# A change to a kernel

A Trainium2 kernel in raw Bass for eight cores. Each change is traced through the code before it is run; then its result is given, and at the end why.

## The inputs

From the reference program:

~~~python
D_MODEL = 1024
BATCH = 8
SEQ = 2048
DEPTH = 1
DEC_BATCH = 128
DEC_SEQ = 8
PAST_LEN = 16384
PAGE_SIZE = 128
D_A = D_MODEL
D_B = D_MODEL
K_A = 3
K_B = 31
PLE_DIM = 256
EPS = 1e-6
LN_EPS = 1e-5
SPLITS = [D_A, 2 * D_A, 3 * D_A, 4 * D_A,
          4 * D_A + D_B, 4 * D_A + 2 * D_B, 4 * D_A + 3 * D_B,
          4 * D_A + 3 * D_B + D_MODEL]
D_IN = 4 * D_A + 3 * D_B + 2 * D_MODEL
kernel_name = "hybrid_shortconv_conformer_conv_decoder_step"
def setup_inputs(seed: int = 0) -> dict:
    key = jax.random.key(seed)
    ks = jax.random.split(key, 24)
    f32 = jnp.float32
    def nrm(k, shape, scale):
        return jax.random.normal(k, shape, f32) * scale
    return {
        "x_prompt": nrm(ks[0], (BATCH, SEQ, D_MODEL), 1.0),
        "x_sample": nrm(ks[1], (DEC_BATCH, DEC_SEQ, D_MODEL), 1.0),
        "state_conv_a": nrm(ks[2], (DEPTH, DEC_BATCH, K_A - 1, D_A), 1.0),
        "state_conv_b": nrm(ks[3], (DEPTH, DEC_BATCH, K_B - 1, D_B), 0.5),
        "p_prompt": nrm(ks[4], (DEPTH, BATCH, SEQ, PLE_DIM), 1.0),
        "p_sample": nrm(ks[5], (DEPTH, DEC_BATCH, DEC_SEQ, PLE_DIM), 1.0),
        "g_mix": 1.0 + nrm(ks[6], (DEPTH, D_MODEL), 0.02),
        "w_in": nrm(ks[7], (DEPTH, D_MODEL, D_IN), D_MODEL ** -0.5),
        "w_conv_a": nrm(ks[8], (DEPTH, K_A, D_A), K_A ** -0.5),
        "w_out_a": nrm(ks[9], (DEPTH, D_A, D_MODEL), D_A ** -0.5),
        "w_conv_b": nrm(ks[10], (DEPTH, K_B, D_B), K_B ** -0.5),
        "b_conv_b": nrm(ks[11], (DEPTH, D_B), 0.02),
        "ln_g": 1.0 + nrm(ks[12], (DEPTH, D_B), 0.02),
        "ln_b": nrm(ks[13], (DEPTH, D_B), 0.02),
        "w_out_b": nrm(ks[14], (DEPTH, D_B, D_MODEL), D_B ** -0.5),
        "w_o": nrm(ks[15], (DEPTH, D_MODEL, D_MODEL), D_MODEL ** -0.5),
        "w_pe": nrm(ks[16], (DEPTH, PLE_DIM, D_MODEL), PLE_DIM ** -0.5),
        "g_ple": 1.0 + nrm(ks[17], (DEPTH, D_MODEL), 0.02),
        "w_pg": nrm(ks[18], (DEPTH, D_MODEL, D_MODEL), D_MODEL ** -0.5),
        "g_final": 1.0 + nrm(ks[19], (D_MODEL,), 0.02),
    }
~~~

## The kernel

This version passes the check below. Parts that the changes do not touch are left out, as marked.

~~~python
import contextlib
import numpy as np
import concourse.bass as bass
import concourse.mybir as mybir
from concourse.bass_utils import run_bass_kernel_spmd
F32 = mybir.dt.float32
BF16 = mybir.dt.bfloat16
AF = mybir.ActivationFunctionType
ALU = mybir.AluOpType
D = 1024
NCH = 8
EPS = 1e-6
LN_EPS = 1e-5
NTOK = 2176
NTB = 1152
V_GMIX, V_GPLE, V_BCONV, V_LNG, V_LNB = 0, 8, 16, 24, 32
V_WCA = 40
NV = 64
BLOCKS = [
    dict(row0=0, t0=0, wb=288, pb=256),
    dict(row0=1152, t0=512, wb=512, pb=512),
]
NP = 512
# ... lines 24 to 35 stand in the diff
NTA = 5
BORDER = [7, 0, 1, 2, 3, 4, 5, 6]
# ... lines 38 to 48 left out
class Block:
    def __init__(self, bi):
        blk = BLOCKS[bi]
        self.bi, self.row0, self.wb, self.pb = bi, blk["row0"], blk["wb"], blk["pb"]
        self.sw = self.wb - self.pb
        self.U = NP // self.pb
        self.uw = 2 * self.wb
        self.n = self.U * self.wb
        self.N = 2 * self.n
        self.last = bi == len(BLOCKS) - 1
# ... lines 59 to 62 left out
    def pcols(self, a):
        return a[:, :, 0:self.pb]
    def scols(self, a):
        return a[:, :, self.pb:self.wb]
# ... lines 67 to 82 left out
class Queue:
    def __init__(self, e, sems, tally, done):
        self.e, self.sems, self.tally, self.done, self.seen = e, sems, tally, done, {}
    def wait_ge(self, *steps):
        for step in steps:
            if step is not None:
                sem, n = self.tally.value(step)
                if self.seen.get(sem, 0) < n:
                    self.seen[sem] = n
                    self.e.wait_ge(self.sems[sem], n)
    def inc(self, *steps):
        self.tally.mark(self.done, 1, steps)
        return self.sems[self.done], 1
    def landed(self, sem, *steps):
        self.tally.mark(sem, 16, steps)
        return self.sems[sem], 16
# ... lines 99 to 111 left out
class Steps:
    def __init__(self, q, tally):
        self.q, self.tally, self.left, self.used = q, tally, {}, []
    def nothing(self, *a, **k):
        pass
# ... lines 117 to 123 stand in the diff
    out_proj = out_res = out_turn = emb = emb_act = emb_act_half = emb_add = final_scale = last_add = last_scale = state_out = nothing
def walk(v):
    left, weights = v.left, v.tally.weights
# ... lines 127 to 129 left out
    def new(what):
# ... lines 131 to 137 left out
    def emptied(un, *steps):
        left["ps", un[1]] = left["ps", un[1] + 1] = steps
# ... lines 140 to 146 left out
    def wuse(nm, j, c0=0):
# ... lines 148 to 187 left out
    def stat(src, after, half=False, sink=None):
# ... lines 189 to 201 left out
    def do_block(B):
        bi, U, nt, last = B.bi, B.U, B.nt, B.last
        nxt = [] if last else blocks[bi + 1].tiles
        count["tmp"] = count["wdif"] = 0
        ntmp = TW // B.uw
        def talloc():
            return new("tmp") % ntmp
        def tleft(t, *steps):
            left["tmp", t] = steps
        def product8(un, t, u, sis=(0, 1), src="u"):
            for si in sis:
                v.product(B, un, t, src, u, si)
        def proj(t, u, src="u"):
# ... lines 215 to 217 left out
        def halves(t, src, u, un):
            for si in range(2):
                for q in range(2):
# ... lines 221 to 227 stand in the diff
        def mm(un):
            return "mm", un[0], 1
# ... lines 230 to 241 left out
        def glu(j, u, bv, bg):
# ... lines 243 to 247 left out
            emptied(bg, ("glu.t", B.bi, j, u))
        def conv(j):
            t = wuse("cv", j), wuse("cw", j)
            parts = [palloc()] + ([palloc()] if B.sw else [])
# ... lines 252 to 263 stand in the diff
            if j == 0:
                v.square_sum(B, j, p, None)
# ... lines 266 to 274 left out
        def layer_stats():
# ... lines 276 to 344 left out
        def weight_sums(c0, ja, jb):
            ca, cb = c0 if type(c0) is tuple else (c0, c0)
            ta, tb = wuse("in", ja, ca), wuse("in", jb, cb)
            i = new("wdif") % 2
            d = ("wx" if ca != cb else "wd", i)
            v.weight_sums(B, (c0, ja), ta, tb, d)
            gw[c0, ja] = ta, tb, d
        def seven(key, keep, evac, fill, mid, order=(1, 0)):
            ta, tb, d = gw.pop(key)
# ... lines 354 to 386 left out
        def seven_gates(c0, ja, jb, fill, mid):
            ga, gb = tget(c0 == 8 or ja == 7), tget(c0 == 8 or jb == 7)
            key = c0, ja
# ... lines 390 to 399 left out
        def glu_late(j):
            t = wuse("in", j, 5)
            bg = proj(t, 0)
            wfree(t, mm(bg))
            glu(j, 0, held2[j], bg)
# ... lines 405 to 412 stand in the diff
            bh, bc = proj(th, 0), proj(tc, 0)
            short_s(j, 0, bh, bc)
# ... lines 415 to 429 left out
            def mid(end):
# ... lines 431 to 447 left out
        def z_part(j, u):
# ... lines 449 to 453 left out
            hv = halves(t, "u", u, un)
# ... lines 455 to 472 left out
        tg, tah, ready = {}, {}, {}
# ... lines 474 to 722 left out
            short_chunk(1)
        for j in range(2, NCH):
# ... lines 725 to 734 stand in the diff
            if j < 5:
                v.half_sums(B, (0, 1, 3)[j - 2])
        flush(pend_taps)
        if bi:
            lru = [0, 2, 1, 3]
        else:
            flush(pend_sums)
            conv(6)
            c = count["pair"]
            lru = [pairs[(c + i) % 4] for i in range(4)]
# ... lines 745 to 755 stand in the diff
            tmp_to_pool(left, B, i)
        if not bi:
            pg = pool.pop([i for i, t in enumerate(pool) if not t[2]][-1])
# ... lines 759 to 763 left out
        assert U == 1 or 0 in o0
        use_pairs(*o0)
# ... lines 766 to 771 stand in the diff
        use_pairs(1)
        touch(1)
        layer_stats()
        weight_sums(7, 4, 5)
# ... lines 776 to 844 left out
        got = out_proj(1)
# ... lines 846 to 875 left out
    for B in blocks:
        do_block(B)
def tmp_to_pool(left, B, i):
    key = "own", (i // 2 if B.U == 2 else i)
    left[key] = left.get(key, ()) + left.get(("tmp", i), ())
def emit(nc, tally):
    def din(name, shape):
        return nc.dram_tensor(name, shape, F32, kind="ExternalInput").ap()
    def dout(name, shape):
        return nc.dram_tensor(name, shape, F32, kind="ExternalOutput").ap()
# ... lines 886 to 892 stand in the diff
    w_cv = din("w_cv", [NCH, 128, D])
    w_cw = din("w_cw", [NCH, 128, D])
    w_o = din("w_o", [D, D])
    w_pg = din("w_pg", [D, D])
    w_pe = din("w_pe", [256, D])
    vecs_d = din("vecs", [128, NV])
    gfin_d = din("gfin", [128, D])
    gmix_d = din("gmix", [128, D])
    y_d = dout("y", [NTOK, D])
# ... lines 902 to 912 stand in the diff
        idb = sb("idb", [128, 128], BF16)
        onesf = sb("onesf", [128, 32], F32)
        vecs = sb("vecs", [128, NV], F32)
        gfin = sb("gfin", [128, D], F32)
        mhalf = sb("mhalf", [128, 1], F32)
        epsb = sb("epsb", [128, 1], F32)
        hista = sb("hista", [128, NCH, 32], F32)
        halo_s = sb("halo_s", [128, NCH, 2], F32)
        uT = sb("uT", [128, NCH, NTB], BF16)
        yaT = sb("yaT", [128, NCH, NTB], BF16)
# ... lines 923 to 929 stand in the diff
        wpg_t = regb[:, 2 * D + 2 * NTB:(NCH + 2) * D + 2 * NTB].rearrange("p (k m) -> p k m", m=D)
        wpe_t = regb[:, 0:2 * D].rearrange("p (k m) -> p k m", m=D)
        pT = regb[:, 2 * D:2 * D + 2 * NTB].rearrange("p (q t) -> p q t", t=NTB)
# ... lines 933 to 943 stand in the diff
        xs = [xsa[:, D * i:D * i + D] for i in range(NXS)]
        xsh = [t.rearrange("p (h m) -> p h m", h=2) for t in xs]
        x0 = [xsh[i] if i < NXS else AB[i - NXS] if i < NXS + 4 else xsh[0] for i in range(9)]
        mis = sb("mis", [128, SEXT0 + 16 * (1 + NPOS)], BF16)
# ... lines 948 to 954 left out
        pgo = [t[:, 12 * HMAX:12 * HMAX + D] for t in (xsb, mis)]
# ... lines 956 to 958 left out
        tmp = sb("tmp", [128, TW], F32)
# ... lines 960 to 963 left out
        vkeeps = [sb(f"vkeep{i}", [128, 2, 64], F32)[:] for i in range(3)]
        skeep = sb("skeep", [128, NCH, 34], F32)
        ps = st.enter_context(nc.psum_tensor("ps", [128, 8, 512], F32))
        psb = ps.bitcast(BF16)
        sem = {nm: st.enter_context(nc.semaphore(nm)) for nm in SEMAPHORES}
        def pp(B, un):
            return ps[:, un[1]:un[1] + 2, 0:B.wb]
        def tmp_at(B, t):
            return tmp[:, B.uw * t:B.uw * t + B.uw]
# ... lines 973 to 984 left out
        def vcol(off, j=0):
            return vecs[:, off + j:off + j + 1]
# ... lines 987 to 990 left out
        def shifted(rows, w, step, n):
            return bass.AP(tensor=rows.tensor, offset=rows.offset, ap=[[NG * w, 32], [step, 4], [1, n]])
# ... lines 993 to 1016 left out
        class Tensor(Steps):
# ... lines 1018 to 1028 left out
            def product(self, B, un, t, src, u, si, part=None):
                q, b = self.q, un[1] + si
                ks = range(NCH) if part is None else range(4 * part, 4 * part + 4)
                c0 = B.uw * u + B.wb * si
# ... lines 1033 to 1036 left out
                if src == "u":
                    q.wait_ge(*[("uT", B.bi, i) for i in range(c0 // 128, (c0 + B.wb + 127) // 128)])
# ... lines 1039 to 1045 left out
            def conv(self, B, j, t, parts):
                q, bi, w_ = self.q, B.bi, [ring[i % NRING] for i in t]
                q.wait_ge(("w", t[0]), ("w", t[1]), ("R", bi, j))
                for i, un in enumerate(parts):
# ... lines 1050 to 1061 stand in the diff
                                                start=(st == 0), stop=(st == 1),
                                                tile_position=(0, 32 * cg), skip_group_check=True)
                    mm.then_inc(*q.inc(("cvr", bi, j, i), *([("cv", bi, j)] if i == len(parts) - 1 else [])))
            def layer_stats(self, B, un, lt):
                q, w = self.q, B.N // 4
                for i, (src, nm) in enumerate(((accs, "accs"), (accq, "accq"))):
                    q.wait_ge("onesf", (nm, B.bi, 7, 0), (nm, B.bi, 7, 1), *self.left.get(("ps", un[1] + i), ()))
# ... lines 1069 to 1073 left out
            def seven(self, B, at, p, b, wsrc, usrc, s, first):
                q, bi, wb = self.q, B.bi, B.wb
                c0 = wb * s
# ... lines 1077 to 1084 left out
                if usrc[0] == "u":
                    k0, c0 = usrc[1], c0 + B.n * usrc[2]
# ... lines 1087 to 1144 left out
        class Scalar(Steps):
            def begin(self):
                q = self.q
                q.e.dma_start(out=vecs[:], in_=vecs_d).then_inc(*q.landed("vecs", "vecs"))
                q.wait_ge("mhalf")
                q.e.activation(out=ssq[:, 63:64], in_=mhalf[:], func=AF.Square)
            def stat(self, k, src, after, half, sink):
                q = self.q
                of = {"x0": x0, "xs": xsh, "A": Abuf, "B": Bbuf}[src[0]][src[1]]
                to = junk if sink is None else xn[sink]
# ... lines 1155 to 1157 left out
                q.e.activation(out=h2(to), in_=of, func=AF.Square, accum_out=ssq[:, k:k + 1]).then_inc(*q.inc(("sq", k)))
            def scale_x0(self, i, k, act):
                q = self.q
                if act:
                    q.wait_ge(("x0", i), ("rsd", k), ("turned", i - 4))
                    q.e.activation(out=h2(xo[i % 4]), in_=x0[i], func=AF.Copy, scale=rsd[:, k:k + 1]) \
                        .then_inc(*q.inc(("xo", i)))
            def glu(self, B, j, u, bv, bg, t):
                q = self.q
# ... lines 1167 to 1193 stand in the diff
                if j == 0:
                    q.wait_ge(*self.left.get("accq", ()))
                    q.e.activation(out=accq[:, r0:r0 + B.n], in_=cbuf[:, j, r0:r0 + B.n], func=AF.Square) \
                        .then_inc(*q.inc(("accq", B.bi, 0, p)))
                    return
                to = tmp_at(B, t) if type(t) is int else tile(B, t)
                q.wait_ge(*self.left.get(("tmp", t) if type(t) is int else t[0:2], ()))
                q.e.activation(out=to[:, 0:B.n], in_=cbuf[:, j, r0:r0 + B.n], func=AF.Square) \
                    .then_inc(*q.inc(("cc", B.bi, j, p)))
            def layer_stats(self, B, un, lt):
                q, w, bi = self.q, B.N // 4, B.bi
                t = tile(B, lt)
                tm, tv, ts = t[:, 0:w], t[:, w:2 * w], t[:, 2 * w:4 * w]
                q.wait_ge(("ls", bi, 0), *self.left.get(lt[0:2], ()))
                q.e.activation(out=tm, in_=ps[:, un[1], 0:w], func=AF.Copy, scale=-1.0 / D).then_inc(*q.inc(("ln.m", bi)))
# ... lines 1209 to 1211 left out
                q.e.activation(out=tv, in_=tv, func=AF.Ln, bias=epsb[:, 0:1]).then_inc(*q.inc(("ln.l", bi)))
# ... lines 1213 to 1294 left out
            def last_add(self, B, ti, be, c):
                q = self.q
                for h in range(2):
                    q.wait_ge(("E", B.bi, ti, h), *self.left.get("junk", ()))
                    q.e.activation(out=junk[:, 512 * h:512 * h + 512], in_=Bbuf[ti % 2][:, h], func=AF.Square,
                                   scale=1.0 / 32, accum_out=ssq[:, c + h:c + h + 1]).then_inc(*q.inc(("sq", c + h)))
# ... lines 1301 to 1306 left out
        class Vector(Steps):
# ... lines 1308 to 1324 left out
            def turn(self, i, b):
                q = self.q
                q.wait_ge("vecs", ("turned", i))
                q.e.tensor_tensor(out=uT[:, :, 128 * i:128 * i + 128],
                                  in0=psb[:, b, :].rearrange("p (k t) -> p k t", t=128),
                                  in1=vecs[:, V_GMIX:V_GMIX + 8].unsqueeze(2).to_broadcast([128, NCH, 128]),
                                  op=ALU.mult).then_inc(*q.inc(("uT", 0, i)))
            def glu(self, B, j, u, bv, bg, t):
                q, gj, v = self.q, 8 * B.bi + j, j % 2
                tg, pv, keep = B.two(tmp_at(B, t)), pp(B, bv), vkeeps[j % 3]
                q.wait_ge(("mm", bv[0], 1), ("glu.t", B.bi, j, u))
# ... lines 1336 to 1344 stand in the diff
                                               op0=ALU.add, op1=ALU.mult)
# ... lines 1346 to 1354 stand in the diff
                if B.last:
                    one = q.e.scalar_tensor_tensor(
# ... lines 1357 to 1378 stand in the diff
                if j == 0:
                    return
                tq = (tmp_at(B, t) if type(t) is int else tile(B, t))[:, 0:B.n]
# ... lines 1382 to 1384 left out
                q.e.tensor_tensor(out=accs[:, cols], in0=cbuf[:, 0, cols] if j == 1 else accs[:, cols],
                                  in1=cbuf[:, j, cols], op=ALU.add).then_inc(*q.inc(("accs", bi, j, p)))
# ... lines 1387 to 1389 left out
            def layer_stats(self, B, un, lt):
# ... lines 1391 to 1393 left out
                q.e.scalar_tensor_tensor(out=tv, in0=ps[:, un[1] + 1, 0:w], scalar=1.0 / D, in1=tv,
                                         op0=ALU.mult, op1=ALU.subtract).then_inc(*q.inc(("ln.d", B.bi)))
            def short_s(self, B, j, u, bh, bc, t):
# ... lines 1397 to 1401 left out
                one = q.e.tensor_tensor(out=B.rows(sext[:, :, 1:1 + NPOS], u), in0=B.split(pc), in1=B.split(th), op=ALU.mult)
                if B.sw:
                    one = q.e.tensor_tensor(out=sexts[:, 32 + 64 * u:96 + 64 * u].rearrange("p (s n) -> p s n", s=2),
                                            in0=B.scols(pc), in1=B.scols(th), op=ALU.mult)
                one.then_inc(*q.inc(("s", B.bi, j, u)))
            def short_taps(self, B, j, u, t, has0):
# ... lines 1408 to 1413 left out
                parts = [[(k, p0, out(t2), src) for k, p0, out, src in taps(B, j, u)]]
# ... lines 1415 to 1417 left out
                for i, ops in enumerate(parts):
                    before = None
                    for k, p0, o, src in ops:
# ... lines 1421 to 1425 left out
                        one = q.e.tensor_scalar(out=o, in0=src, scalar1=wt[0], scalar2=None, op0=ALU.mult) if k == 0 else \
                            q.e.scalar_tensor_tensor(out=o, in0=src, scalar=wt[k], in1=o, op0=ALU.mult, op1=ALU.add)
                        one.then_inc(*q.inc((*name, i, k, p0), *([(*name, i, 2)] if (k, p0) == ops[-1][0:2] else [])))
            def short_gate(self, B, j, u, t, z):
                q = self.q
                q.wait_ge(("tp", B.bi, j, u, 1 if B.sw else 0, 2), ("z", B.bi, j, u), *self.left.get("yaT", ()))
                q.e.tensor_tensor(out=B.rng(yaT[:, j], u).rearrange("p (s n) -> p s n", s=2), in0=B.two(tmp_at(B, t)),
                                  in1=B.two(tmp_at(B, z)), op=ALU.mult).then_inc(*q.inc(("ya", B.bi, j, u)))
            def branch_z(self, B, j, u, bz, bb, t):
                q, tz = self.q, B.two(tmp_at(B, t))
                q.wait_ge(("mm", bb[0], 1), ("zs", B.bi, j, u))
                q.e.tensor_tensor(out=tz, in0=pp(B, bb), in1=tz, op=ALU.mult).then_inc(*q.inc(("z", B.bi, j, u)))
# ... lines 1438 to 1446 left out
            def weight_sums(self, B, key, ta, tb, d):
                q = self.q
                name = "gw", B.bi, *key
                d0, d1, d2 = dif[d[0]][d[1]]
# ... lines 1451 to 1457 stand in the diff
                q.e.tensor_tensor(out=W[:, 0:512], in0=W[:, 512:D], in1=W[:, 0:512], op=ALU.subtract) \
                    .then_inc(*q.inc((*name, 2)))
                q.wait_ge((*name, 1))
                q.e.tensor_tensor(out=d2, in0=A[:, 512:D], in1=d1, op=ALU.subtract).then_inc(*q.inc((*name, 3)))
            def seven_plus(self, B, at, n, to, b, kp):
                q, wb = self.q, B.wb
# ... lines 1464 to 1467 left out
            def seven_mul(self, B, at, h, tz, tv, src, step):
# ... lines 1469 to 1471 left out
                q.e.tensor_tensor(out=a, in0=tmp_at(B, tv)[:, 0:B.n] if src is None else ps[:, src, 0:B.wb], in1=a,
                                  op=ALU.mult).then_inc(*q.inc(("ev", *at, 1, h), *([("z", B.bi, at[2], 0)] if h else [])))
            def norm(self, B, j, u):
                q, c = self.q, B.rng(cbuf[:, j], u)
                q.wait_ge(("c", B.bi, j), ("ln", B.bi, u, 0))
                q.e.tensor_tensor(out=c, in0=c, in1=B.rng(accs, u), op=ALU.mult).then_inc(*q.inc(("n0", B.bi, j, u)))
# ... lines 1478 to 1550 left out
        class Pool(Steps):
# ... lines 1552 to 1556 left out
            def load_weight(self, t, key):
                q, k = self.q, t % NRING
                nm, c0, j = key
                src = w_in[c0 * NCH + j, :, :] if nm == "in" else {"oa": w_oa, "ob": w_ob, "cv": w_cv, "cw": w_cw}[nm][j, :, :]
                q.wait_ge(*self.left.get(("ring", k), ()))
                q.e.dma_start(out=ring[k][:, :], in_=src).then_inc(*q.landed(f"ring{k}", ("w", t)))
            def stat(self, k, src, after, half, sink):
                q, f = self.q, 4.0 if half else 1.0
                q.wait_ge(("sq", k))
                q.e.tensor_scalar(out=msq[:, k:k + 1], in0=ssq[:, k:k + 1], scalar1=f / D, scalar2=f * EPS,
                                  op0=ALU.mult, op1=ALU.add).then_inc(*q.inc(("msq", k)))
                q.wait_ge("mhalf", ("msq", k))
                q.e.tensor_tensor(out=rsd[:, k:k + 1], in0=msq[:, k:k + 1], in1=mhalf[:, 0:1], op=ALU.pow) \
                    .then_inc(*q.inc(("rsd", k)))
            def sample_hist(self, j):
# ... lines 1572 to 1588 stand in the diff
                q.wait_ge(("ln.m", B.bi), ("ln.r", B.bi))
                q.e.tensor_tensor(out=t[:, 3 * w:4 * w], in0=t[:, 0:w], in1=t[:, 2 * w:3 * w], op=ALU.mult) \
                    .then_inc(*q.inc(("ln.x", B.bi)))
            def short_in(self, B, j):
                q = self.q
                q.wait_ge(("keep", 0, j) if B.bi else "halo", *self.left.get("sext", ()))
                one = q.e.tensor_copy(out=sext[:, 6:8, 0:1], in_=halo_s[:, j, :].unsqueeze(2))
                if B.sw:
                    q.wait_ge("hista")
                    one = q.e.tensor_copy(out=sexts[:, 0:32], in_=hista[:, j, :])
                one.then_inc(*q.inc(("sx", B.bi, j)))
            def short_keep(self, B, j):
                q = self.q
                sk = skeep[:, j, :].rearrange("p (s w) -> p s w", s=2)
                to = sk[:, :, 0:1] if B.last else halo_s[:, j, :].unsqueeze(2)
                q.wait_ge(("s", B.bi, j, B.U - 1), ("sx", B.bi, j))
                one = q.e.tensor_copy(out=to, in_=sext[:, 6:8, NPOS:NPOS + 1])
                if B.sw:
                    one = q.e.tensor_copy(out=sk[:, :, 1:17], in_=sexts[:, 128:160].rearrange("p (s w) -> p s w", s=2))
                one.then_inc(*q.inc(("keep", B.bi, j)))
            def last_weight(self, B, nm, k):
                q = self.q
                to, src = {"wo": (wo_t, w_o), "wpe": (wpe_t, w_pe)}[nm]
# ... lines 1612 to 1632 left out
        class Sync(Steps):
            def x0_in(self, i):
                q = self.q
                sem_ = f"x0_{i}" if i < NXS + 4 else "xs0"
                q.e.dma_start(out=x0[i], in_=h2(x_d[128 * i:128 * i + 128, :])).then_inc(*q.landed(sem_, ("x0", i)))
            def begin(self):
# ... lines 1639 to 1642 left out
                q.e.dma_start(out=hista[:], in_=sa_d).then_inc(*q.landed("hista", "hista"))
# ... lines 1644 to 1646 left out
            def load_x(self, u, slot, row):
                q = self.q
                q.wait_ge(*self.left.get(("xs", slot), ()))
# ... lines 1650 to 1678 stand in the diff
                q.wait_ge(("ln.x", bi))
                q.e.dma_start(out=lnd[bi].rearrange("q (g w) -> g q w", g=4),
                              in_=tile(B, lt)[0:128:32, 2 * w:4 * w].rearrange("p (q w) -> p q w", q=2)) \
                    .then_inc(*q.landed("lnw", ("lnw", bi)))
                q.wait_ge(("lnw", bi))
                for u in range(B.U):
                    for i, dst in enumerate((accs, accq)):
                        q.e.dma_start(out=B.rng(dst, u),
                                      in_=lnd[bi][i:i + 1, B.uw * u:B.uw * u + B.uw].to_broadcast([128, B.uw])) \
                            .then_inc(*q.landed(f"ln{i}{u}", ("ln", bi, u, i)))
            def gate_weight_in(self, k):
# ... lines 1690 to 1694 left out
                q.e.dma_start(out=gate_in(PG, k), in_=w_pg[128 * k:128 * k + 128, :]) \
                    .then_inc(*q.landed(f"pgs{k % 2}", ("pgs", k)))
# ... lines 1697 to 1706 left out
            def load_gfin(self):
                q = self.q
                q.wait_ge(("pgm", 6))
                q.e.dma_start(out=gfin[:], in_=gfin_d).then_inc(*q.landed("gfin", "gfin"))
            def load_gmix(self, B, gm):
                q = self.q
                q.wait_ge(*self.left.get(gm[0:2], ()))
                q.e.dma_start(out=tile(B, gm)[:, 0:D], in_=gmix_d).then_inc(*q.landed("gmix", "gmix"))
            def transpose_next(self, B, what, ti, to):
                q, i = self.q, ti % 2
                if what == "uT":
                    q.wait_ge(("xn", ti))
                    q.e.dma_start_transpose(out=uT[:, :, 128 * ti:128 * ti + 128], in_=xn[i]) \
                        .then_inc(*q.landed(f"tr{i}", ("uT", 1, ti)))
                else:
                    q.wait_ge(("xb", B.bi, ti, 1), *self.left.get(("u2", i), ()))
                    q.e.dma_start_transpose(out=u2Ts[i][:], in_=xb[i]).then_inc(*q.landed(f"u2{i}", ("u2T", B.bi, ti)))
            def final_scale(self, B, ti, k):
                q, row0 = self.q, B.tiles[ti]
                q.wait_ge(("D", B.bi, ti))
                q.e.dma_start(out=h2(y_d[row0:row0 + 128, :]), in_=Bbuf[ti % 2]) \
# ... lines 1728 to 1734 stand in the diff
                q.e.dma_start(out=sk_d, in_=skeep[:]).then_inc(*q.landed("sk", "sk"))
            def last_scale(self, B, ti, c):
                q, row0 = self.q, B.tiles[ti]
                q.wait_ge(("lg", 0))
                q.e.dma_start(out=y_d[row0:row0 + 128, 0:512], in_=Bbuf[ti % 2][:, 0]).then_inc(*q.landed("yl0", ("yl", 0)))
            def end(self):
                n0, n1 = ntiles
                self.q.wait_ge(("yl", 0), ("yl", 1), "sk", "hist", *[("ko", 8 + j) for j in range(5, 8)],
# ... lines 1743 to 1757 left out
        def _(e):
            sp = Sync(Queue(e, sem, tally, "sp_done"), tally)
            walk(sp)
            sp.end()
# ... lines 1762 to 1768 stand in the diff
           g_mix, w_in, w_conv_a, w_out_a, w_conv_b, b_conv_b, ln_g, ln_b,
           w_out_b, w_o, w_pe, g_ple, w_pg, g_final):
    f = lambda a: np.ascontiguousarray(np.asarray(a, dtype=np.float32))
# ... lines 1772 to 1787 left out
    for st, sh, pi, po in np.ndindex(2, 4, 8, 8):
# ... lines 1789 to 1799 left out
    gord = (128 * np.arange(8)[:, None] + np.arange(128).reshape(NG, 4).T.reshape(1, 128)).reshape(D)
# ... lines 1801 to 1803 left out
    ginv = np.argsort(gord)
# ... lines 1805 to 1809 left out
    for c in range(NC):
# ... lines 1811 to 1814 left out
        m["x"] = np.concatenate([x_prompt[c], xs_], axis=0)[rows]
        m["pT"] = np.ascontiguousarray(np.concatenate([p_prompt[0, c], ps_], axis=0)[rows].T).reshape(2, 128, NTOK)
        sa = state_conv_a[0, s0:s0 + 16]
# ... lines 1818 to 1824 stand in the diff
    res = run_bass_kernel_spmd(_CACHE["nc"], in_maps, core_ids=list(range(NC)))
    R = res.results
    yo = [R[c]["y"][inv] for c in range(NC)]
# ... lines 1828 to 1830 left out
    def sk(c):
        return R[c]["sk"].transpose(1, 0, 2).reshape(D, 2, 17)
    nca_p = np.stack([sk(c)[:, :, 0].T for c in range(NC)], axis=0)[None]
# ... lines 1834 to 1840 stand in the diff
    out = (y_prompt, y_sample, nca_p, ncb_p, nca_s, ncb_s)
    return tuple(np.ascontiguousarray(o, dtype=np.float32) for o in out)
~~~

## The check

Each version is built for the chip and then run in the instruction-level simulator with its race detector on. The run must end, and the outputs must be finite and agree with the reference within bounds. A version can fail by a data race, a semaphore race, a deadlock, NaN or inf, wrong values, a read of memory that it has not written, or a refusal by the build. The simulator fills memory that was never written with NaN and refuses most reads of bytes that still belong to an earlier tile.

## Change 1, to the kernel above

~~~diff
--- before.py
+++ after.py
@@ -24,12 +24,11 @@
 NPOS = 128
 HV = 4
 WP = HV + NPOS
-WS = 5 * 16
 NG = 32
 NRING = 14
 NXS = 4
 TW = 6 * D
-RP, RS = NG * WP, NG * WS
+RP, RS = NG * WP, 2 * NG * 16
 SEXT0 = 6 * D
 HMAX = NTB // 2
 XT0 = 2 * HMAX
@@ -117,7 +116,7 @@
     begin = identity = load_x0 = fill = stat = scale_x0 = turn = load_weight = load_x = sample_hist = nothing
     last_weight = gate_weight_in = gate_weight_scale = gate_weight_load = nothing
     scale_next = transpose_next = load_gmix = load_gfin = load_p = carry_state = drain = nothing
-    product = glu = glu_out = conv = conv_out = square_sum = layer_stats = layer_spread = nothing
+    product = glu = glu_out = conv = conv_out = conv_bias = square_sum = layer_stats = layer_spread = nothing
     short_in = short_s = short_tap0 = short_taps = short_gate = short_keep = branch_z = nothing
     half_sums = weight_sums = seven = seven_copy = seven_plus = seven_gate = seven_silu = seven_mul = nothing
     norm = norm_silu = silu_z = yb_mul = gate_tanh = merge = merge_sum = nothing
@@ -221,7 +220,7 @@
                     v.product(B, un, t, src, u, si, q)
                     if (si, q) != (1, 1):
                         yield
-        pend_taps, pend_sums, pend_fin = [], [], []
+        pend_taps, pend_sums, pend_fin, pend_bias = [], [], [], []
         def flush(work):
             while work:
                 work.pop(0)()
@@ -252,12 +251,17 @@
             v.conv(B, j, t, parts)
             for ti in t:
                 wfree(ti, ("cv", bi, j))
-            ts = talloc() if B.sw else None
-            v.conv_out(B, j, parts, ts)
+            ts, tm = talloc() if B.sw else None, []
+            while j == NCH - 1 and len(tm) < U:
+                tm = [t for t in tm if t != ntmp - 1] + [talloc()]
+            v.conv_out(B, j, parts, tm, ts)
             for i, un in enumerate(parts):
-                emptied(un, ("ca", bi, j, i))
+                emptied(un, ("ta", bi, j, i))
+            for t in tm:
+                tleft(t, ("tb", bi, j, 0))
             if B.sw:
-                tleft(ts, ("tb", bi, j, 1))
+                tleft(ts, ("c", bi, j))
+            pend_bias.append(lambda: v.conv_bias(B, j, ts))
             for p in range(2):
                 pend_sums.append(lambda *a, p=p: square_sum(j, p, *a))
         def square_sum(j, p, take=None):
@@ -405,8 +409,8 @@
             v.glu_out(B, j)
         def short_pair(j, filler):
             flush(pend_taps)
+            weight_sums((3, 0), j, j)
             flush(pend_sums)
-            weight_sums((3, 0), j, j)
             v.short_in(B, j)
             use_pairs(1 if j > 1 else 0, 3)
             th, tc = wuse("in", j, 2), wuse("in", j, 1)
@@ -725,10 +729,12 @@
             if bi:
                 use_pairs(0)
                 glu_late(j)
+                flush(pend_bias)
                 short_pair(j, value(j + 1) if j < NCH - 1 else gate_gen(0))
                 continue
             conv(j - 2)
             glu_proj(j)
+            flush(pend_bias)
             short_chunk(j)
             if j + 1 < NCH:
                 v.sample_hist(j + 1)
@@ -745,11 +751,14 @@
         use_pairs(*lru)
         if not bi:
             gate_plain(0)
-        flush(pend_sums)
+            flush(pend_bias)
+            flush(pend_sums)
         gate_plain(1)
+        flush(pend_bias)
         if not bi:
             v.half_sums(B, 2)
         weight_sums(7, 2, 3)
+        flush(pend_sums)
         use_pairs(*(lru[0:2] if U == 2 else lru[2:3]))
         conv(7)
         for i in range(ntmp):
@@ -766,6 +775,7 @@
         touch(*o0)
         queue(("a", 0))
         rest()
+        flush(pend_bias)
         mids = [lambda f=f: f(tget) for f in pend_sums]
         pend_sums.clear()
         gates("a", 7, 2, 3, ("a", 1), mids=mids)
@@ -886,7 +896,7 @@
     x_d = din("x", [NTOK, D])
     pT_d = din("pT", [2, 128, NTOK])
     sa_d = din("sa", [128, NCH, 32])
-    sb_d = din("sb", [D, 512])
+    sb_d = din("sb", [NCH, 128, RS])
     w_in = din("w_in", [9 * NCH, 128, D])
     w_oa = din("w_oa", [NCH, 128, D])
     w_ob = din("w_ob", [NCH, 128, D])
@@ -902,11 +912,11 @@
     vk_d = dout("vk", [D, 2, 16])
     vs_d = dout("vs", [D, 2, 64])
     sk_d = dout("sk", [128, NCH, 34])
-    hist_d = dout("hist", [D, 512])
+    hist_d = dout("hist", [D, RS // 2])
     vd = [nc.dram_tensor(f"vd{i}", [NCH, 8, 128, WP], BF16).ap() for i in range(2)]
     lnd = [nc.dram_tensor(f"lnd{i}", [2, Block(i).N], F32).ap() for i in range(2)]
     wpgd = nc.dram_tensor("wpgd", [NCH, 128, D], BF16).ap()
-    vsd = nc.dram_tensor("vsd", [NCH, 8, 128, WS], BF16).ap()
+    vsd = nc.dram_tensor("vsd", [NCH, 128, RS], BF16).ap()
     with contextlib.ExitStack() as st:
         def sb(name, shape, dt):
             return st.enter_context(nc.sbuf_tensor("t_" + name, shape, dt))
@@ -923,7 +933,7 @@
         cbuf = sb("cbuf", [128, NCH, NTB], F32)
         cbufb = cbuf.bitcast(BF16)
         ring = [sb(f"ring{i}", [128, D], BF16) for i in range(NRING)]
-        reg = sb("reg", [128, RP + RS], F32)
+        reg = sb("reg", [128, ((NCH + 2) * D + 2 * NTB) // 2], F32)
         regb = reg.bitcast(BF16)
         R = [regb[:, RP * i:RP * (i + 1)] for i in range(2)]
         Rs = [regb[:, 2 * RP + RS * i:2 * RP + RS * (i + 1)] for i in range(2)]
@@ -933,11 +943,11 @@
         wo_t = cbufb[:, :, NTB:NTB + D]
         AB = [cbuf[:, 2 * i:2 * i + 2, 0:512] for i in range(4)]
         Abuf, Bbuf = AB[0:2], AB[2:4]
-        vta = sb("vt", [128, 2 * 8 * (WP + WS)], BF16)
+        vta = sb("vt", [128, 2 * 1536], BF16)
         vtf = [vta[:, 8 * WP * i:8 * WP * (i + 1)].rearrange("p (s w) -> p s w", s=8) for i in range(2)]
         vt = [t[:, :, HV:WP] for t in vtf]
-        vts = [vta[:, 16 * WP + 8 * WS * i:16 * WP + 8 * WS * (i + 1)] for i in range(2)]
-        vth, vtn = [[t[:, a:b].rearrange("p (s w) -> p s w", s=8) for t in vts] for a, b in ((0, 512), (512, 640))]
+        vtn = [vta[:, 16 * WP + 128 * i:16 * WP + 128 * (i + 1)] for i in range(2)]
+        halo_v = sb("halo_v", [128, NCH, 8, HV], BF16)
         sexts = sb("sexts", [128, 160], F32)[:]
         xsa = sb("xs", [128, NXS * D], F32)
         xsb = xsa.bitcast(BF16)
@@ -1050,12 +1060,12 @@
                     if i:
                         q.wait_ge(("Rs", bi, j))
                     q.wait_ge(*self.left.get(("ps", un[1]), ()), *self.left.get(("ps", un[1] + 1), ()))
-                    src, wr, first, n = ((R[j % 2], WP, HV, NPOS), (Rs[j % 2], WS, 16, 16))[i]
+                    src, n = ((R[j % 2], NPOS), (Rs[j % 2], 16))[i]
                     for k in range(8):
                         for st in range(2):
                             for cg in range(4):
                                 g = 8 * cg + k
-                                c0 = wr * g + (0, first)[i] + (0 if i else first) - st * (16 if i else 1)
+                                c0 = RS // 2 * st + 16 * g if i else WP * g + HV - st
                                 o = ps[32 * cg:32 * cg + 32, un[1], 32 * k:32 * k + n] if i else \
                                     ps[32 * cg:32 * cg + 32, un[1] + k // 4, n * (k % 4):n * (k % 4) + n]
                                 mm = q.e.matmul(o, lhsT=w_[st][:, 32 * g:32 * g + 32], rhs=src[:, c0:c0 + n],
@@ -1167,27 +1177,18 @@
                 q.wait_ge(("mm", bg[0], 1), *self.left.get(("tmp", t), ()))
                 q.e.activation(out=B.two(tmp_at(B, t)), in_=pp(B, bg), func=AF.Tanh, scale=0.5) \
                     .then_inc(*q.inc(("glu.t", B.bi, j, u)))
-            def conv_out(self, B, j, parts, ts):
-                q = self.q
-                for i, un in enumerate(parts):
-                    q.wait_ge(("tb", B.bi, j, i))
-                    c = cbuf[:, j, 0:B.N].rearrange("p (s n) -> p s n", s=2 * B.U)
-                    end = [("c", B.bi, j)] if i == len(parts) - 1 else []
-                    if i == 0:
-                        for u in range(2):
-                            src = ps[:, un[1]:un[1] + 2, :].rearrange("p b (x a l) -> p a (b x) l", a=8, l=32)
-                            to = c[:, B.U * u:B.U * u + B.U, 0:B.pb].rearrange("p s (a x l) -> p s a x l", x=4, l=32)
-                            for h in range(B.U):
-                                na = 4 // B.U
-                                a0 = 4 * u + na * h
-                                q.e.activation(out=to[:, h], in_=src[:, a0:a0 + na], func=AF.Identity, scale=0.5,
-                                               bias=vcol(V_BCONV, j)) \
-                                    .then_inc(*q.inc(*([("ca", B.bi, j, 0), *end] if (u, h) == (1, B.U - 1) else [])))
-                    else:
-                        src = ps[:, un[1], 0:256].rearrange("p (s a l) -> p s a l", s=4, l=32)[:, :, :, 0:16]
-                        to = c[:, :, B.pb:B.wb].rearrange("p s (a l) -> p s a l", l=16)
-                        q.e.activation(out=to, in_=src, func=AF.Identity, scale=0.5, bias=vcol(V_BCONV, j)) \
-                            .then_inc(*q.inc(("ca", B.bi, j, 1), *end))
+            def conv_bias(self, B, j, ts):
+                q = self.q
+                c = cbuf[:, j, 0:B.N].rearrange("p (s n) -> p s n", s=2 * B.U)
+                q.wait_ge(("tb", B.bi, j, 0))
+                q.e.activation(out=B.pcols(c), in_=B.pcols(c), func=AF.Identity, scale=0.5, bias=vcol(V_BCONV, j)) \
+                    .then_inc(*q.inc(*([] if B.sw else [("c", B.bi, j)])))
+                if B.sw:
+                    q.wait_ge(("tb", B.bi, j, 1))
+                    src = tmp_at(B, ts)[:, 256:512].rearrange("p (s a l) -> p s a l", s=4, l=32)[:, :, :, 0:16]
+                    to = B.scols(c).rearrange("p s (a l) -> p s a l", l=16)
+                    q.e.activation(out=to, in_=src, func=AF.Identity, scale=1.0, bias=vcol(V_BCONV, j)) \
+                        .then_inc(*q.inc(("c", B.bi, j)))
             def square_sum(self, B, j, p, t):
                 q, r0 = self.q, B.n * p
                 q.wait_ge(("c", B.bi, j))
@@ -1336,9 +1337,7 @@
                 if gj >= 2:
                     q.wait_ge(("vd", gj - 2))
                     if gj - 2 < NCH:
-                        q.wait_ge(("vdh", gj - 2))
-                    if B.sw:
-                        q.wait_ge(("vsd", gj - 2))
+                        q.wait_ge(("vh", gj - 2))
                 if B.bi:
                     q.wait_ge(*self.left.get(("wd", j % 2), ()))
                 one = q.e.scalar_tensor_tensor(out=B.rows(vt[v], u), in0=B.split(tg), scalar=1.0, in1=B.split(pv),
@@ -1346,9 +1345,6 @@
                 if gj >= 3:
                     q.wait_ge(("ko", gj - (3 if j >= 3 else (2, 2, 5)[j])))
                 if B.sw:
-                    q.e.scalar_tensor_tensor(
-                        out=vts[v][:, 512 + 64 * u:576 + 64 * u].rearrange("p (s n) -> p s n", s=2), in0=B.scols(tg), scalar=1.0,
-                        in1=B.scols(pv), op0=ALU.add, op1=ALU.mult)
                     one = q.e.scalar_tensor_tensor(
                         out=keep[:, u, :].rearrange("p (s n) -> p s n", s=2), in0=B.scols(tg), scalar=1.0,
                         in1=B.scols(pv), op0=ALU.add, op1=ALU.mult)
@@ -1357,22 +1353,32 @@
                         out=keep[:, :, 0:16].rearrange("p s (a n) -> p s a n", n=4), in0=B.split(tg)[:, :, :, NPOS - 4:],
                         scalar=1.0, in1=B.split(pv)[:, :, :, NPOS - 4:], op0=ALU.add, op1=ALU.mult)
                 one.then_inc(*q.inc(("glu", B.bi, j, u)))
-            def conv_out(self, B, j, parts, ts):
+            def conv_out(self, B, j, parts, tm, ts):
                 q, bi = self.q, B.bi
-                sides = []
-                for i, un in enumerate(parts):
-                    if i == 0:
-                        got, mid = ps[:, un[1]:un[1] + 2, :], cbuf[:, j, 0:1024]
-                        q.wait_ge(("cvr", bi, j, 0), *self.left.get(("c", j), ()))
+                mid = [tmp[:, B.uw * tm[0]:B.uw * tm[0] + 1024] if tm else cbuf[:, j + 1, 0:1024]]
+                q.wait_ge(("cvr", bi, j, 0), *self.left.get(("c", j), ()))
+                for key in [("tmp", t) for t in tm] or [("c", j + 1)]:
+                    q.wait_ge(*self.left.get(key, ()))
+                q.e.transpose(out=mid[0], in_=ps[:, parts[0][1]:parts[0][1] + 2, :]).then_inc(*q.inc(("ta", bi, j, 0)))
+                if B.sw:
+                    mid.append(tmp_at(B, ts)[:, 0:256])
+                    q.wait_ge(("cvr", bi, j, 1), *self.left.get(("tmp", ts), ()))
+                    q.e.transpose(out=mid[1], in_=ps[:, parts[1][1], 0:256]).then_inc(*q.inc(("ta", bi, j, 1)))
+                c = B.pcols(cbuf[:, j, 0:B.N].rearrange("p (s n) -> p s n", s=2 * B.U))
+                q.wait_ge(("ta", bi, j, 0))
+                for a in range(B.U):
+                    if B.U == 2:
+                        src = mid[0].rearrange("p (k x s a c) -> p a (x s) k c", k=8, x=4, a=2, c=4)[:, a]
+                        to = c[:, :, NPOS * a:NPOS * a + NPOS].rearrange("p s (x l) -> p x s l", x=4)
                     else:
-                        got, mid = ps[:, un[1], 0:256], tmp_at(B, ts)[:, 0:256]
-                        q.wait_ge(("cvr", bi, j, 1), *self.left.get(("tmp", ts), ()))
-                    sides.append((got, mid))
-                    q.e.transpose(out=mid, in_=got).then_inc(*q.inc(("ta", bi, j, i)))
-                for i, (got, mid) in enumerate(sides):
-                    q.wait_ge(("ta", bi, j, i))
-                    q.e.transpose(out=got, in_=mid.rearrange("p (k x c) -> p x k c", k=8, c=4)) \
-                        .then_inc(*q.inc(("tb", bi, j, i)))
+                        src = mid[0].rearrange("p (k x c) -> p x k c", k=8, c=4)
+                        to = cbuf[:, j, 0:B.N].rearrange("p (h x l) -> p x h l", x=4, l=32)
+                    one = q.e.transpose(out=to, in_=src)
+                one.then_inc(*q.inc(("tb", bi, j, 0)))
+                if B.sw:
+                    q.wait_ge(("ta", bi, j, 1))
+                    q.e.transpose(out=tmp_at(B, ts)[:, 256:512], in_=mid[1].rearrange("p (k x c) -> p x k c", k=8, c=4)) \
+                        .then_inc(*q.inc(("tb", bi, j, 1)))
             def square_sum(self, B, j, p, t):
                 q, bi = self.q, B.bi
                 cols = slice(B.n * p, B.n * p + B.n)
@@ -1451,7 +1457,7 @@
                 A, W = ring[ta % NRING], ring[tb % NRING]
                 q.wait_ge(("w", ta), ("w", tb), *self.left.get(d, ()))
                 if d[0] == "wd":
-                    q.wait_ge(*[("vd", 8 * B.bi + i) for i in (6, 7)], *[("vdh", i) for i in (6, 7) if not B.bi])
+                    q.wait_ge(*[("vd", 8 * B.bi + i) for i in (6, 7)], *[(nm, i) for nm in ("vh", "vsd") for i in (6, 7) if not B.bi])
                 q.e.tensor_tensor(out=d0, in0=W[:, 0:512], in1=A[:, 0:512], op=ALU.subtract).then_inc(*q.inc((*name, 0)))
                 q.wait_ge((*name, 0))
                 q.e.tensor_tensor(out=d1, in0=W[:, 512:D], in1=d0, op=ALU.subtract).then_inc(*q.inc((*name, 1)))
@@ -1572,17 +1578,22 @@
                 q = self.q
                 if j >= 2:
                     q.wait_ge(("vsd", j - 2))
-                q.e.dma_start(out=vts[j % 2][:, 0:512], in_=sb_d[128 * j:128 * j + 128, :]) \
-                    .then_inc(*q.landed(f"vts{j % 2}", ("vtsh", j)))
+                q.e.dma_start(out=vsd[j], in_=sb_d[j]).then_inc(*q.landed(f"vts{j % 2}", ("vtsh", j)))
             def glu_out(self, B, j):
                 q, gj = self.q, 8 * B.bi + j
-                keep, hist = vkeeps[j % 3][:, :, 0:64 if B.sw else 16], vts[j % 2][:, 0:512]
+                keep, v = vkeeps[j % 3][:, :, 0:64 if B.sw else 16], j % 2
+                if B.bi:
+                    q.wait_ge(("vd", gj - 2), ("vh", j), *self.left.get(("wd", 0), ()), *self.left.get(("wd", 1), ()))
+                    q.e.tensor_copy(out=vtf[v][:, :, 0:HV], in_=halo_v[:, j]).then_inc(*q.inc(("vh", gj)))
                 q.wait_ge(("glu", B.bi, j, B.U - 1))
+                if not B.bi:
+                    q.e.tensor_copy(out=halo_v[:, j], in_=vt[v][:, :, NPOS - HV:]).then_inc(*q.inc(("vh", gj)))
                 q.e.tensor_scalar(out=keep, in0=keep, scalar1=0.5, scalar2=None, op0=ALU.mult).then_inc(*q.inc(("vk", gj)))
                 if B.sw:
-                    q.wait_ge(("vtsh", j))
-                    q.e.tensor_scalar(out=hist, in0=hist, scalar1=2.0, scalar2=None, op0=ALU.mult) \
-                        .then_inc(*q.inc(("vt2", j)))
+                    q.wait_ge(("vk", gj))
+                    if j >= 2:
+                        q.wait_ge(("vsd", j - 2))
+                    q.e.tensor_copy(out=vtn[v], in_=vkeeps[j % 3].rearrange("p s n -> p (s n)")).then_inc(*q.inc(("vn", j)))
             def layer_stats(self, B, un, lt):
                 q, w = self.q, B.N // 4
                 t = tile(B, lt)
@@ -1650,29 +1661,24 @@
                 q.e.dma_start(out=xs[slot], in_=x_d[row:row + 128, :]).then_inc(*q.landed(f"xs{slot}", ("x", u)))
             def glu_out(self, B, j):
                 q, bi, v = self.q, B.bi, j % 2
-                gj, h0 = 8 * bi + j, HV if bi else 0
-                q.wait_ge(("vtz", v), ("glu", bi, j, B.U - 1))
-                q.e.dma_start(out=vd[bi][j, :, :, h0:].rearrange("s p w -> p s w"), in_=vtf[v][:, :, h0:]) \
-                    .then_inc(*q.landed(f"vd{v}", ("vd", gj)))
-                if not B.last:
-                    q.e.dma_start(out=vd[bi + 1][j, :, :, 0:HV].rearrange("s p w -> p s w"), in_=vt[v][:, :, NPOS - HV:]) \
-                        .then_inc(*q.landed(f"vdh{v}", ("vdh", gj)))
+                gj = 8 * bi + j
+                q.wait_ge(("vh", gj) if bi else ("vtz", v), ("glu", bi, j, B.U - 1))
+                q.e.dma_start(out=vd[bi][j].rearrange("s p w -> p s w"), in_=vtf[v]).then_inc(*q.landed(f"vd{v}", ("vd", gj)))
                 if B.sw:
-                    q.wait_ge(("vt2", j))
-                    for (a, b), part in (((0, 64), vth[v]), ((64, 80), vtn[v])):
-                        q.e.dma_start(out=vsd[j, :, :, a:b].rearrange("s p w -> p s w"), in_=part) \
-                            .then_inc(*q.landed(f"vsd{v}", *([("vsd", gj)] if a else [])))
+                    q.wait_ge(("vn", j), ("vtsh", j))
+                    new = vsd[j].rearrange("(a b s) (h g n) -> s h b g a n", a=8, b=4, h=2, n=16)[3, 0]
+                    for c4 in range(4):
+                        q.e.dma_start(out=new[c4], in_=vtn[v][32 * c4:32 * c4 + 32, :].rearrange("p (s n) -> p s n", s=8)) \
+                            .then_inc(*q.landed(f"vsd{v}", *([("vsd", gj)] if c4 == 3 else [])))
                 q.wait_ge(("vk", gj))
                 q.e.dma_start(out=(vs_d if B.sw else vk_d)[128 * j:128 * j + 128, :, :],
                               in_=vkeeps[j % 3][:, :, 0:64 if B.sw else 16]).then_inc(*q.landed(f"vk{j % 3}", ("ko", gj)))
                 q.wait_ge(("vd", gj), *self.left.get(("R", v), ()))
-                if bi:
-                    q.wait_ge(("vdh", j))
                 q.e.dma_start(out=R[v][:, HV - 1:RP], in_=shifted(vd[bi][j], WP, 1, RP - HV + 1)) \
                     .then_inc(*q.landed(f"R{v}", ("R", bi, j)))
                 if B.sw:
                     q.wait_ge(("vsd", gj))
-                    q.e.dma_start(out=Rs[v][:, 0:RS - 48], in_=shifted(vsd[j], WS, 16, RS - 48)) \
+                    q.e.dma_start(out=Rs[v], in_=vsd[j]) \
                         .then_inc(*q.landed(f"Rs{v}", ("Rs", bi, j)))
             def layer_spread(self, B, lt):
                 q, w, bi = self.q, B.N // 4, B.bi
@@ -1728,7 +1734,7 @@
                     .then_inc(*q.landed(f"y{ti % 2}", ("y", B.bi, ti)))
             def carry_state(self):
                 q = self.q
-                q.e.dma_start(out=hist_d, in_=sb_d).then_inc(*q.landed("hist", "hist"))
+                q.e.dma_start(out=hist_d.rearrange("(j p) n -> j p n", p=128), in_=sb_d[:, :, 0:RS // 2]).then_inc(*q.landed("hist", "hist"))
             def state_out(self):
                 q = self.q
                 q.wait_ge(("keep", 0, 7), ("keep", 1, 7))
@@ -1762,7 +1768,7 @@
 SEMAPHORES = ["pe_done", "act_done", "dve_done", "pool_done", "vecs", "hista", "lnw", "gfin", "gmix", "pT", "sk",
               "hist"] + [f"ring{i}" for i in range(NRING)] + [f"xs{i}" for i in range(NXS)] + \
     [f"{nm}{i}" for nm in ("x0_", "wo", "wpg") for i in range(8)] + [f"vk{i}" for i in range(3)] + \
-    [f"{nm}{i}" for nm in ("vts", "wpe", "pgs", "pgo", "ln0", "ln1", "vd", "vdh", "vsd", "R", "Rs", "tr", "u2", "y", "yl")
+    [f"{nm}{i}" for nm in ("vts", "wpe", "pgs", "pgo", "ln0", "ln1", "vd", "vsd", "R", "Rs", "tr", "u2", "y", "yl")
      for i in range(2)]
 _CACHE = {}
 def kernel(x_prompt, x_sample, state_conv_a, state_conv_b, p_prompt, p_sample,
@@ -1818,7 +1824,11 @@
         m["sa"] = np.ascontiguousarray(sa.transpose(2, 1, 0).reshape(8, 128, 32).transpose(1, 0, 2))
         sb_ = np.zeros((16, 32, D), np.float32)
         sb_[:, 2:] = state_conv_b[0, s0:s0 + 16]
-        m["sb"] = np.ascontiguousarray(sb_.reshape(16, 4, 8, D).transpose(3, 2, 1, 0)[gord]).reshape(D, 512)
+        hv = sb_.reshape(16, 4, 8, D).transpose(3, 2, 1, 0)[gord].reshape(NCH, 4, NG, 8, 4, 16).transpose(0, 3, 1, 4, 2, 5)
+        hs = np.zeros((NCH, 8, 4, 4, 2, NG, 16), np.float32)
+        hs[:, :, :, :, 0] = hv[:, :, :, [1, 2, 3, 0]]
+        hs[:, :, :, 0, 1] = hv[:, :, :, 0]
+        m["sb"] = hs.reshape(NCH, 128, RS)
         in_maps.append(m)
     if "nc" not in _CACHE:
         _CACHE["nc"] = build_program()
@@ -1834,7 +1844,8 @@
     nca_s = np.concatenate([sk(c)[:, :, 1:].transpose(2, 1, 0) for c in range(NC)], axis=0)[None]
     ncb_p = np.stack([R[c]["vk"][ginv].reshape(D, 8, 4).transpose(2, 1, 0).reshape(32, D)[2:] for c in range(NC)], axis=0)[None]
     def nb(c):
-        h = R[c]["hist"][ginv].reshape(D, 8, 4, 16).transpose(3, 2, 1, 0).reshape(16, 32, D)[:, 10:]
+        h = R[c]["hist"].reshape(NCH, 8, 4, 4, NG, 16)[:, :, :, [3, 0, 1, 2]].transpose(0, 2, 4, 1, 3, 5)
+        h = h.reshape(D, 8, 4, 16)[ginv].transpose(3, 2, 1, 0).reshape(16, 32, D)[:, 10:]
         v = R[c]["vs"][ginv].reshape(D, 8, 16).transpose(2, 1, 0)
         return np.concatenate([h, v], axis=1)
     ncb_s = np.concatenate([nb(c) for c in range(NC)], axis=0)[None]
~~~

### Trace

1. The hunks, in order.
   - `WS` goes. `RS` becomes 2\*32\*16 = 1024, and a `conv_bias` step is added.
   - A `pend_bias` list is added. `conv` now allocates scratch `tm` for j = 7, passes it to `conv_out`, frees PSUM at `ta`, and frees `ts` at `c`.
   - `short_pair`, the main loop and the tail get `flush(pend_bias)` and moved `flush(pend_sums)`.
   - DRAM `sb` and `vsd` change shape, and `hist` is now written `[D, RS // 2]`, still 512 columns. `reg` and `vta` change size; `vth` goes; `vtn` is flat; `halo_v` is new.
   - The conv matmul's `c0` for the sample part changes.
   - Scalar `conv_out` becomes `conv_bias`. Vector `glu` drops a write and changes waits. Vector `conv_out` now transposes into SBUF.
   - Pool `sample_hist` and `glu_out`, Sync `glu_out`, `carry_state`, the semaphore list and the host packing change.

2. Sizes. `reg` is (10\*1024 + 2\*1152)/2 = 6272 fp32, or 12544 bf16. R takes 8448 and Rs 2048, ending at 10496. `wpg_t` ends at (8+2)\*1024 + 2304 = 12544. Everything fits. `vta` is 3072 bf16: `vtf` ends at 2112 and `vtn` at 2368. SBUF shrinks overall despite `halo_v`'s 512 bytes.

3. Is the sample history placed right? The old columns were 80g + 16 - 16\*st with partition shift x, so st=0 saw blocks x+1 and st=1 saw blocks x. The new half 0 holds `[1, 2, 3, 0]`, with entry 3 overwritten by the new block; half 1 holds block 0 at shift 0 and zeros elsewhere. The zeros agree if the st=1 weights are nonzero only at shift 0; the loop filling them is left out. The partition is (a, c, shift) both in `hs` and in `"(a b s) (h g n) -> s h b g a n"` at `[3, 0]`. `new[c4]` is [32, 8, 16], matching `vtn[v][32 * c4:...]`. On the way back, `[3, 0, 1, 2]` inverts `[1, 2, 3, 0]`. Closed on the printed lines.

4. Who orders the writes to `vsd[j]`? Pool's DMA fills it with an fp32-to-bf16 cast; the Trainium skill's DMA page allows a cast only from GpSimd, which is where it is issued. Sync waits `("vn", j), ("vtsh", j)` before its four writes, and loads Rs after `("vsd", gj)`, marked on the fourth and so at the full count. Ordered.

5. Scaling. The old history was doubled and the output halved. Now `vtn` copies `keep` after its 0.5 and after `("vk", gj)`, while `conv_bias` uses 1.0 for sample columns and 0.5 for prompt columns. Consistent. A later `glu` rewriting `vkeeps[j % 3]` waits `ko`, and Sync issued that DMA only after `vn`, so the copy has finished.

6. Halo. In block 0, Pool copies the last 4 columns after `glu` and marks `vh`. DVE waits `("vh", gj - 2)` before overwriting `vt`, and the weight sums wait `vh` 6 and 7. In block 1, j=0, Pool waits `vd` 6, `vh` 0 and both `wd` releases, then writes the first 4 columns; Sync waits `("vh", 8)` before `vd`. This replaces `vdh`, and every wait removed has a counterpart.

7. Scratch. For j = 0..6 the first transpose goes to `cbuf[:, j + 1, 0:1024]` after `("c", j + 1)` releases. Conv j+1 writes its result there later, behind DVE's own wait for `("ta", bi, j + 1, 0)`, a later count than conv j's transposes. For j = 7 in block 0, `ntmp` = 6144//576 = 10; the loop drops tile 9 as a first tile, so two adjacent tiles give 1152 ≥ 1024 columns. In block 1 a tile has 1024 columns. Both `ta` waits stand before the second transposes read.

8. Could ACT wait on itself? Block 0 tail: conv(6), `gate_plain(0)`, bias, sums: the squares follow the bias. For conv(7), `ts` is released by `("c", 0, 7)` while its bias comes after `rest()`. Whether `rest()` puts ACT on that tile is in left-out lines, so this remains a possibility without proof.

9. Does the second transpose keep the old token order? Take the old code first. The matmul writes column k\*128 + pos. After the first 32x32 transpose the column is k\*128 + 32\*xx + m with m = 4a + c, where xx is the 32-position group and a the row 0..7. The view `"p (k x c) -> p x k c"` then numbers blocks X = 8\*xx + a. The old second transpose wrote block X at PSUM column 32\*X. ACT then read `"p b (x a l) -> p a (b x) l"` and wrote row a, position 32\*xx + l, which is column a\*128 + 32\*xx + l in block 1.

10. Block 0 (U = 2). The source `"p (k x s a c) -> p a (x s) k c"` at fixed a gives blocks in order (x, s), with X = 8x + 2s + a. The target `"p s (x l) -> p x s l"` also iterates x, then s. For a=1, block 5 has x=1, s=1 on both sides and lands in s=1 at 128 + 32, as before. Correct.

11. Block 1 (U = 1). The source is `"p (k x c) -> p x k c"`, so block m is xx = m//8, a = m%8. The target is `"p (h x l) -> p h x l", x=4, l=32`, so block m goes to h = m//4, x = m%4, which is simply column 32m.
   - m=0: column 0, required 0.
   - m=1: xx=0, a=1, required column 128; written to 32.
   - m=8: xx=1, a=0, required 32; written to 256.
   - m=31: xx=3, a=7, required 7\*128+96 = 992; written to 992.

   Here the target iterates h outside x, while the source, like block 0's target, has x outside. The 32-token groups are permuted.

12. Does a later line undo the permutation? `conv_bias` works in place on `B.pcols(c)` with the same AP for input and output. `square_sum` and `norm` take `cbuf` columns straight, so the layer statistics follow the permuted tokens, but the norm output then meets the z branch and the residual, whose token order did not change. The permuted data is finite and fully written (all 1024 columns), so neither NaN nor an unwritten read arises from it.

13. Forecast. The certain fault is the block order in the `else` branch of Vector `conv_out`: on every schedule, block 1's 1024 prompt tokens on each core receive the conv branch of other tokens, finite and far outside any bound. The ACT self-wait of step 8 is only possible, resting on unseen lines. Wrong values are expected.

Verdict before the run: it gives wrong values (chance of passing: 4 in 100).

### Result

The version passed the check. It also gave the right result on a Trainium2 chip.

## Why change 1 passed

A near version failed with a semaphore race:

~~~text
SemaphoreRace: Pool (I-10089) increments semaphore 157:vts0 from 16 to 32 and is not ordered after SP (I-10801)'s wait for it >= 16, which can be met by Pool (I-10058) (incremented it to 16) and also by this update: on hardware the wait may pass after either.
~~~

From that version to this one:

~~~diff
--- before.py
+++ after.py
@@ -1577,4 +1577,6 @@
             def sample_hist(self, j):
                 q = self.q
+                if j >= 2:
+                    q.wait_ge(("vsd", j - 2))
                 q.e.dma_start(out=vsd[j], in_=sb_d[j]).then_inc(*q.landed(f"vts{j % 2}", ("vtsh", j)))
             def glu_out(self, B, j):
~~~

The version is right where it could most easily have broken: one semaphore per parity in `sample_hist`. Each `sample_hist` DMA adds 16 to `vts{j % 2}`, so history 0 and history 2 share `vts0`. On SP, `q.wait_ge(("vn", j), ("vtsh", j))` is a wait for a count of that semaphore.

Now that each DMA writes its own `vsd[j]`, no shared buffer seems to need `q.wait_ge(("vsd", j - 2))` on Pool. It is still needed for the count. `("vsd", j - 2)` is marked on the last of the DMAs that SP issues after its own wait for `vtsh` of j - 2, so Pool cannot add the second 16 until that wait has passed.

The near version lacks exactly those two lines. Its message reports Pool raising `vts0` from 16 to 32, unordered after SP's wait for 16; likely this is `sample_hist(2)` against the wait for history 0, though the message names only instruction ids. The rule, that a wait must not be open to two increments, comes from the message. The DMA page gives a related warning, that two DMAs in flight on one semaphore can fill each other's count.

The values hold too: block 1's transpose target restores the token order. The near version on a chip: not run.

The trace in hindsight. Step 11 is a false step. It takes the target to iterate h outside x, with block m at column 32m, but the printed line is `rearrange("p (h x l) -> p x h l", x=4, l=32)`. The target therefore iterates x outside h, just as the source iterates X = 8x + a. Block 1 goes to column 128, block 8 to 32 and block 31 to 992, all as required. The trace assumed the view kept its written order; the printed right-hand side shows otherwise. Steps 12 and 13 follow from that misreading and fall with it.

Step 4 ordered the bytes of `vsd[j]` but never counted `vts0` across j and j + 2, the risk that the near version shows. Step 8 left a self-wait of ACT possible; the passing version has the same order of calls and the run ended, so no such deadlock occurred. Step 3 closed on a condition about weights that it did not test; the values agree in the run.

To carry over. When a reused buffer is replaced by one per index but its DMA semaphore is still shared by parity, check that the next increment is still ordered after the other engine's wait or after the increments which that wait counts. Read a rearrange through to its right-hand side before permuting blocks by hand.
